# A change to a kernel

A Trainium2 kernel in raw Bass. Each change is traced through the code before it is run; then its result is given, and at the end why.

## The inputs

From the reference program:

~~~python
D_MODEL = 1024
BATCH = 1
SEQ = 512
DEPTH = 1
N_META = 16
BLOCK = 128
MLA_HEADS = 8
QK_NOPE = 64
QK_ROPE = 32
V_HEAD = 64
Q_LORA = 256
KV_LORA = 128
ROPE_THETA = 10000.0
MLA_WIDTH = MLA_HEADS * V_HEAD
CONV_CH = 512
CONV_K = 31
CONV_WIDTH = CONV_CH
MIX_WIDTH = MLA_WIDTH + CONV_WIDTH
IN_COLS = 2 * CONV_CH + Q_LORA + KV_LORA + QK_ROPE
N_KEYS = 128
N_EXPERTS = N_KEYS * N_KEYS
PEER_HEADS = 8
PEER_DK = 128
PEER_DK_HALF = PEER_DK // 2
PEER_TOPK = 16
PEER_CHUNK = 128
NORM_EPS = 1e-6
DEPTH_2 = 2
N_A_LAYERS = DEPTH_2 // 2
N_B_LAYERS = DEPTH_2 - N_A_LAYERS
CONV_WIDTH_2 = 3
FFN_HIDDEN = -(-8 * D_MODEL // (3 * 256)) * 256
N_HEADS = 16
N_KV_GROUPS = 4
HEADS_PER_GROUP = N_HEADS // N_KV_GROUPS
HEAD_DIM = 64
L_CMP = 32
D_CMP = 16
L_SLC = 64
N_SEL = 16
WINDOW = 512
CMP_HIDDEN = 256
Q_BLOCK = 64
N_KV_SETS = 6
RMS_EPS = 1e-5
NEG_INF = -1e30
FORCE_BONUS = 1e4
_drawn_inputs = setup_inputs
def setup_inputs(seed=0):
    out = dict(first_inputs(seed))
    for name, value in second_inputs(seed + 1).items():
        if name != "x":
            out[name + "_2"] = value
    return out
def setup_inputs(seed=0):
    import zlib
    import numpy as np
    out = dict(_drawn_inputs(seed))
    spreads = {}
    factors = {'g_q': 3.397,
     'b_conv_ln': 3.054,
     'g_out_attn': 3.25,
     'g_out_conv': 3.24,
     'g_ffn_norm': 7.147,
     'kv_norm_2': 8.0,
     'cmp_pe_k_2': 22.827,
     'cmp_pe_v_2': 60.604,
     'b_norm_2': 8.0,
     'f_norm_2': 3.506}
    for name, (base, spread) in spreads.items():
        noise = np.random.default_rng([zlib.crc32(name.encode()), seed]).standard_normal(out[name].shape)
        drawn = base * np.exp(spread * noise) if base else spread * noise
        out[name] = __import__('jax').numpy.asarray(drawn.astype(out[name].dtype))
    for name, factor in factors.items():
        out[name] = (out[name] * factor).astype(out[name].dtype)
    return out
~~~

## The kernel

This version passes the check below. Parts that the changes do not touch are left out, as marked.

~~~python
from contextlib import ExitStack
import numpy as np
import concourse.bass as bass
from concourse import mybir
F32 = mybir.dt.float32
F32R = mybir.dt.float32r
F16 = mybir.dt.float16
BF16 = mybir.dt.bfloat16
U32 = mybir.dt.uint32
ALU = mybir.AluOpType
ACT = mybir.ActivationFunctionType
AX = mybir.AxisListType.X
P = 128
D = 1024
DT = D // P
SEQ = 512
NMETA = 16
# ... lines 18 to 20 left out
ST = SEQ // P
# ... lines 22 to 31 left out
NK = 128
PH = 8
# ... lines 34 to 37 left out
F = 2816
FT = F // P
NH = 16
NG = 4
HPG = NH // NG
HD = 64
LC = 32
DC = 16
NC = (SEQ - LC) // DC + 1
# ... lines 47 to 74 left out
        self.eng, self.sem, self.n = eng, sem, 0
# ... lines 76 to 86 left out
        sb = Lined(nc, ctx)
# ... lines 88 to 92 left out
        self.ident = sb("ident", [P, P])
# ... lines 94 to 105 left out
def weights(t):
    def gu(layer):
        return pieces(t["f_w_gu"][layer * 2 * FT * P:(layer + 1) * 2 * FT * P, :], 2 * FT, D)
    def down(layer):
        rows = pieces(t["f_w_down"][layer * DT * P:(layer + 1) * DT * P, :], DT, F)
        return [w[:, a * P:b * P] for w in rows for a, b in DOWN]
    front_tiles = {("ckv", 0): t["w_ckv"][:, :], ("krope", 0): t["w_krope"][:, :]}
    for name, where, n, cols in (("cq", "w_cq", 2, D), ("q", "w_uq", 4, 4 * P)):
# ... lines 114 to 130 left out
        self.kit, self.nc, self.name = kit, kit.nc, name
# ... lines 132 to 141 left out
    def sb(self, name, shape, dt=F32):
        return Lined(self.nc, self.ctx, f"{self.name}_")(name, shape, dt)
    def banks(self, n=8):
        return self.ctx.enter_context(self.nc.psum_tensor(f"{self.name}_psum", [P, n, 512], F32))
    def sem(self, name):
        self.sems.append(self.nc.alloc_semaphore(f"{self.name}_{name}"))
        return self.sems[-1]
class Feed:
# ... lines 150 to 153 left out
        self.hi = sb("w_hi", [P, self.SLOTS, D], F32R)
        self.lo = sb("w_lo", [P, self.SLOTS, D], F32R)
# ... lines 156 to 172 left out
    def round_to(self, act, m):
        for n in range(self.n_rounded, min(m, len(self.tiles))):
# ... lines 175 to 178 left out
            act.activation(self.hi[:, x, 0:c], self.buf[:, x, 0:c], ACT.Copy).then_inc(self.rounded, 1)
        self.n_rounded = max(self.n_rounded, min(m, len(self.tiles)))
    def split_to(self, eng, m):
        for n in range(self.n_split, min(m, len(self.tiles))):
# ... lines 183 to 187 left out
            eng.tensor_tensor(self.lo[:, x, 0:c], self.buf[:, x, 0:c], self.hi[:, x, 0:c].bitcast(F32),
                              ALU.subtract).then_inc(self.split, 1)
# ... lines 190 to 206 left out
def product(pe, out, w, x, start, stop):
    pe.matmul(out, w[0], x[0], start=start, stop=False)
    pe.matmul(out, w[0], x[1], start=False, stop=False)
    return pe.matmul(out, w[1], x[0], start=False, stop=stop)
# ... lines 211 to 213 left out
class SplitLinear:
    def __init__(self, st, slots, tiles, part, name="lin"):
        self.slots, self.tiles, self.ring = slots, tiles, part
        assert part.count >= len(tiles)
        self.index, self.place = {}, []
# ... lines 219 to 227 left out
    def run(self, pe, only=None):
        for n, x in enumerate(self.tiles):
# ... lines 230 to 239 left out
            if x["folds"] > 1:
                for fold in range(x["folds"]):
                    for i, k in enumerate(x["ks"]):
# ... lines 243 to 245 left out
                        pair = x["rhs"](k)[0]
# ... lines 247 to 272 left out
class Split:
    def __init__(self, hi, lo):
        self.hi, self.lo = hi, lo
    def pair(self, *at):
        return self.hi[at], self.lo[at]
    def write_hi(self, dve, at, src):
        return dve.tensor_copy(self.hi[at], src)
    def write_lo(self, dve, at, src):
        return dve.tensor_tensor(self.lo[at], src, self.hi[at].bitcast(F32), ALU.subtract)
    def write_all(self, dve, own, src, n, there):
        for k in range(n + 1):
            if k:
                own.wait()
            if k < n:
                own.step(self.write_hi(dve, (slice(None), k), src[:, k, :]))
            if k:
                self.write_lo(dve, (slice(None), k - 1), src[:, k - 1, :]).then_inc(there, 1)
# ... lines 290 to 294 left out
class Norm:
    def __init__(self, st, name, src, dst, n, width, eps, gain, ps, parts, need=None, bufs=None, split=None):
        self.kit = st.kit
        self.src, self.dst, self.n, self.eps, self.gain = src, dst, n, eps, gain
        self.ps, self.parts, self.need, self.dim, self.split = ps, parts, need, n * P, split
        self.width = width
# ... lines 301 to 311 left out
    def cols(self, x):
# ... lines 313 to 321 left out
    def squares(self, act):
        for j in range(self.n):
# ... lines 324 to 328 left out
            act.activation(self.sq[:, j % 2, :], self.src(j), ACT.Square).then_inc(self.squared, 1)
# ... lines 330 to 370 left out
class SumNorm(Norm):
# ... lines 372 to 375 left out
    def squares(self, act):
        for j in range(self.n):
            act.wait_ge(self.need[0], self.need[1](j))
            act.activation(self.sq[:, j, :], self.src(j), ACT.Square).then_inc(self.squared, 1)
# ... lines 380 to 390 left out
class Late:
    def __init__(self, st, name, src, n, eps, gain, ps, need=None, square_gain=None, like=None, bufs=None):
        self.kit, self.src, self.n, self.eps, self.gain = st.kit, src, n, eps, gain
        self.ps, self.need, self.square_gain = ps, need, square_gain
# ... lines 395 to 408 left out
        self.after = like
    def on_act(self, act, j0, j1):
        for j in range(j0, j1):
# ... lines 412 to 417 left out
            if self.square_gain is None:
                act.activation(self.sq[:, j % 2, :], self.src(j), ACT.Square).then_inc(self.squared, 1)
            else:
                act.activation(self.sq[:, j % 2, :], self.src(j), ACT.Square, scale=self.square_gain(j)).then_inc(self.squared, 1)
# ... lines 422 to 435 left out
    def high_on_act(self, act, to, j0=0, j1=None):
        for j in range(j0, self.n if j1 is None else j1):
            if self.need is not None:
                act.wait_ge(self.need[0], self.need[1](j))
            act.activation(to.hi[:, j, :], self.src(j), ACT.Copy, scale=self.gain(j)).then_inc(self.high, 1)
# ... lines 441 to 458 left out
class Conv:
    def __init__(self, kit, src, acc):
        self.kit, self.src, self.acc = kit, src, acc
# ... lines 462 to 465 left out
    def run(self, dve, own, m, there=CT):
        for _ in range(m):
# ... lines 468 to 472 left out
            src, acc = self.src[:, c, NMETA + k:NMETA + k + SEQ], self.acc[:, c, :]
# ... lines 474 to 489 left out
def front(kit, out):
    nc, t = kit.nc, kit.t
    with Stage(kit, "front") as st:
        ps = st.banks()
        hn = out["hn"]
        conv_in, conv = out["conv_in"], out["conv"]
        rows = st.sb("rows", [P, 4, T1])
# ... lines 497 to 505 left out
        gains_in, side = st.sem("gains_loaded"), st.sem("side_loaded")
# ... lines 507 to 539 left out
        with nc.Block() as block:
            @block.sync
            def _(sp):
# ... lines 543 to 549 left out
                sp.dma_start(cos[:, :], t["c_cos"]).then_inc(side, 16)
                sp.dma_start(sin[:, :], t["c_sin"]).then_inc(side, 16)
                sp.dma_start(wkv[:, :], t["w_ukv"]).then_inc(side, 16)
                sp.dma_start(kit.ident[:, :], t["c_ident"]).then_inc(side, 16)
                sp.dma_start(kit.tri[:, :], t["c_tri2"]).then_inc(side, 16)
                lin.ring.load_to(sp, len(tiles) + 3)
            @block.tensor
            def _(pe):
                def keys(c):
                    if c == 0:
                        pe.wait_ge(kn.out, 1)
                        pe.wait_ge(qn.var, 1)
                        pe.wait_ge(side, 80)
# ... lines 563 to 568 left out
                def vals(j):
                    pe.wait_ge(kv_free, HEADS // 2 if j < 2 else HEADS // 2 + j - 1)
                    lo, m = (NMETA + j * P, P) if j < ST else (0, NMETA)
# ... lines 572 to 589 left out
            def _(act):
# ... lines 591 to 594 left out
                for key in order:
# ... lines 596 to 623 left out
                    for what, c in beside.get(key, ()):
                        if what == "kv":
                            act.wait_ge(kv_done, c + 1)
                            for e in range(2):
                                act.activation(two(out["kT"][0:NOPE, 2 * c + e, :]),
                                               ps[e * NOPE:(e + 1) * NOPE, 6:8, 0:HT], ACT.Copy).then_inc(act_steps, 1)
# ... lines 630 to 632 left out
                        else:
                            act.wait_ge(kv_done, HEADS // 2 + c + 1)
                            m = P if c < ST else NMETA
                            act.activation(out["v"][0:m, c, :], ps[0:m, 6 + c % 2, :], ACT.Copy).then_inc(kv_free, 1)
# ... lines 637 to 644 left out
            def _(dve):
                own = Count(dve, own_sem)
                dve.wait_ge(gains_in, 16)
                for j in range(DT + 1):
# ... lines 649 to 653 left out
                    if j:
                        dve.scalar_tensor_tensor(out=hn.lo[:, j - 1, :], in0=kit.hT[:, j - 1, :],
                                                 scalar=kit.gain("g_mix_norm", j - 1), in1=hn.hi[:, j - 1, :].bitcast(F32),
                                                 op0=ALU.mult, op1=ALU.subtract).then_inc(mix.out, 1)
# ... lines 658 to 662 left out
                for key in order:
# ... lines 664 to 702 left out
                    elif kind == "krope":
                        slot, free = lin.arrived(dve, key)
                        dve.wait_ge(side, 80)
# ... lines 706 to 729 left out
class Attention:
    def __init__(self, st, items, s_slots, pt_slots, o_slots, pcols, flush, lag=2):
        self.items, self.st = items, st
        self.ident = st.kit.ident
        self.S, self.PT, self.O, self.flush = s_slots, pt_slots, o_slots, flush
        self.lag = lag
        self.R = lag + 2
# ... lines 737 to 747 left out
    def on_pe(self, pe, between=None, ahead=None):
        it, s, n_items = self.items, self.s, len(self.items)
        for n in range(n_items + self.lag + 1):
            if n < n_items:
# ... lines 752 to 757 left out
                mm.then_inc(s["scored"], 1)
            if ahead is not None:
                ahead(n)
            if self.lag <= n < n_items + self.lag:
# ... lines 762 to 770 left out
                mm.then_inc(s["turned"], 1)
            if n >= self.lag + 1:
# ... lines 773 to 778 left out
                pt = self.pts[:, m % 3, :]
# ... lines 780 to 785 left out
    def on_act(self, act, between=None):
        it, s, n_items = self.items, self.s, len(self.items)
        for n in range(n_items + self.lag + 1):
            if n < n_items:
                x = it[n]
                act.wait_ge(s["maxed"], n + 1)
                if n >= self.R:
                    act.wait_ge(s["turned"], n - self.R + 1)
# ... lines 794 to 796 left out
            if 0 <= n - 1 < n_items:
# ... lines 798 to 800 left out
                act.activation(pr, pr, ACT.Copy, scale=self.rl[:, m % 4:m % 4 + 1]).then_inc(s["scaled"], 1)
            if self.lag <= n < n_items + self.lag:
                m = n - self.lag
                x = it[m]
                act.wait_ge(s["turned"], m + 1)
# ... lines 806 to 828 left out
    def on_dve(self, dve, between=None):
# ... lines 830 to 832 left out
        for n in range(n_items + self.lag + 3):
            m = n - back
            if n < n_items:
                x = it[n]
                S = self.S[n % len(self.S)]
                dve.wait_ge(s["scored"], n + 1)
# ... lines 839 to 848 left out
            if n < n_items:
                cn = slice(n % 4, n % 4 + 1)
                dve.wait_ge(own.sem, masked)
                dve.tensor_reduce(self.nm[:, cn], S[:, x["lo"]:x["hi"]], AX, ALU.min).then_inc(s["maxed"], 1)
            if between is not None:
                between(n)
def mla(kit, io):
    nc = kit.nc
    with Stage(kit, "mla") as st:
        ps = st.banks()
# ... lines 859 to 862 left out
        for hp in range(HEADS // 2):
            for j in range(ST):
                for h in (2 * hp, 2 * hp + 1):
                    keys = (j + 1) * P
                    items.append(dict(
                        q=io["qT"][:, h, j * P:(j + 1) * P],
                        ks=[(io["kT"][:, h, 0:NMETA], off), (io["kT"][:, h, NMETA:NMETA + keys], 512)],
                        lo=off, hi=512 + keys, mask=(512 + j * P, kit.tri[:, :]),
# ... lines 871 to 873 left out
                        bank=hp, start=True, stop=True))
# ... lines 875 to 897 left out
        with nc.Block() as block:
# ... lines 899 to 948 left out
            def _(dve):
                own, taps = Count(dve, own_sem), Count(dve, conv_sem)
                conv.new_stage()
                def centre():
                    dve.wait_ge(ln_sum, 1)
                    own.link(dve.tensor_scalar(mu[:, :], ps[:, 6, :], 1.0 / CC, None, ALU.mult))
                    for c in range(CT):
                        dve.tensor_tensor(acc[:, c, :], acc[:, c, :], mu[:, :], ALU.subtract).then_inc(centred, 1)
# ... lines 957 to 992 left out
def peer(kit, io):
# ... lines 994 to 996 left out
    with Stage(kit, "peer") as st:
        ps = st.banks()
        xn, idx4, gate4 = io["xn"], io["idx"], io["gate"]
        base = nc.sbuf_base
# ... lines 1001 to 1003 left out
        keys = at("keys", 0, [P, PH, NK])
# ... lines 1005 to 1046 left out
        rows = nc.alloc_sbuf_tensor_at("peer_token_rows", [P, D], F32, offset=G_at)
# ... lines 1048 to 1070 left out
        scored = st.sem("scored")
# ... lines 1072 to 1076 left out
        turned = st.sem("turned")
# ... lines 1078 to 1106 left out
        PAIRS = (0, 2, 6)
# ... lines 1108 to 1147 left out
        with nc.Block() as block:
            @block.sync
            def _(sp):
                sp.dma_start(keys[:, :, :], t["peer_keys"].rearrange("p (h n) -> p h n", h=PH)).then_inc(keys_in, 16)
# ... lines 1152 to 1166 left out
                for c in range(NK + 1):
# ... lines 1168 to 1172 left out
                    if c == TURN + 3:
                        sp.wait_ge(experts_known, 2)
                        sp.wait_ge(rows_copied, 1)
                        for x in groups:
                            n, t0 = x["n"], x["first"] - (SEQ - P)
                            for e in range(x["rep"]):
                                sp.dma_start(x["mine"][e * n:(e + 1) * n, :, :],
                                             chosen[t0:t0 + n, :, e * n:(e + 1) * n]).then_inc(spread, 16)
                                sp.dma_start(x["row"][e * n:(e + 1) * n, :], rows[t0:t0 + n, :]).then_inc(spread, 16)
# ... lines 1182 to 1220 left out
            def _(pe):
# ... lines 1222 to 1231 left out
                def score(r, half):
# ... lines 1233 to 1236 left out
                    for h in range(PH):
                        lo = half * (P // 2)
# ... lines 1239 to 1241 left out
                    mm.then_inc(scored, 1)
                def turn(j):
# ... lines 1244 to 1248 left out
                    mm.then_inc(turned, 1)
# ... lines 1250 to 1311 left out
            def _(act):
                act.activation(an.sq[:, 0, :], an.src(CT - 1), ACT.Square).then_inc(an.squared, 1)
                for k in ORDER:
                    g = kit.gain("g_out_attn", k) if k < CT else 1.0
                    act.activation(mix.hi[:, k, :], io["mixT"][:, k, :], ACT.Copy, scale=g).then_inc(mix_high, 1)
# ... lines 1317 to 1326 left out
                def keep_scores(j, half):
                    act.wait_ge(scored, 2 * j + half + 1)
                    if j:
                        act.wait_ge(s_used, j)
                    for i in range(2):
                        act.activation(sc[:, :, :].rearrange("p (h a) n -> p h a n", a=2)[:, 4 * i:4 * i + 4, half, :],
                                       ps[:, 4 + i, :].rearrange("p (h n) -> p h n", h=4), ACT.Copy).then_inc(s_copied, 1)
                def keep_gates(b):
# ... lines 1335 to 1337 left out
                    for i in range(PER):
                        m = PER * b + i
                        act.wait_ge(gated, m + 1)
                        act.activation(Gs[:, s % 2, :, at0 + 4 * i:at0 + 4 * i + 4],
                                       ps[:, 2 + m % 2, :].rearrange("p (t n) -> p n t", n=NK), ACT.Copy).then_inc(gcopied, 1)
# ... lines 1343 to 1347 left out
                for c in range(NK):
# ... lines 1349 to 1353 left out
                    if c == 2:
                        act.activation(unit[:, :], kit.ident[:, :], ACT.Copy).then_inc(unit_made, 1)
# ... lines 1356 to 1371 left out
            def _(dve):
# ... lines 1373 to 1380 left out
                for n in range(DT):
                    lin.ring.done_by(dve, n + 1)
                    bank, x = PAIRS[n % 3], otmp[:, n % 2, :]
                    own.link(dve.tensor_tensor(x, ps[:, bank + 1, :], an.rs[:, :], ALU.mult))
                    dve.tensor_tensor(x, x, ps[:, bank, :], ALU.add).then_inc(o_free, 1)
# ... lines 1386 to 1444 left out
                for r, j in enumerate(ROUTE):
# ... lines 1446 to 1500 left out
                    dve.tensor_tensor(tops[:, :, :], tops[:, :, :], tot[:, :].unsqueeze(2).to_broadcast([P, PH, TOPK]),
                                      ALU.subtract).then_inc(shifted, 1)
# ... lines 1503 to 1547 left out
                    dve.wait_ge(turned, r + 1)
# ... lines 1549 to 1554 left out
                    dve.tensor_tensor(gate4[:, 1, :, :], fourfold(2), gate4[:, 0, :, :], ALU.subtract).then_inc(taken, 1)
# ... lines 1556 to 1561 left out
                dve.wait_ge(turned, ST)
# ... lines 1563 to 1625 left out
def short(kit):
    nc, t = kit.nc, kit.t
    with Stage(kit, "short") as st:
        ps = st.banks()
# ... lines 1630 to 1651 left out
        with nc.Block() as block:
# ... lines 1653 to 1674 left out
            def _(act):
# ... lines 1676 to 1687 left out
                for i in range(DT):
# ... lines 1689 to 1691 left out
                    act.activation(cbuf[:, i % 2, :], slot[:, 0, :], ACT.Copy).then_inc(copied, 1)
# ... lines 1693 to 1740 left out
def ffn(kit, layer, final=None):
    nc, t = kit.nc, kit.t
    with Stage(kit, f"ffn{layer}") as st:
        ps = st.banks()
# ... lines 1745 to 1841 left out
def nsa_in(kit, io):
    nc, t = kit.nc, kit.t
    with Stage(kit, "nsain") as st:
        ps = st.banks()
# ... lines 1846 to 1856 left out
        side = st.sem("side_loaded")
# ... lines 1858 to 1898 left out
        with nc.Block() as block:
            @block.sync
            def _(sp):
                lin.ring.load_to(sp, 3)
                sp.dma_start(w1[:, :, :], t["cmp_w1"][0:P, :].rearrange("p (m c) -> p m c", c=CH)).then_inc(w1_in[0], 16)
                sp.dma_start(w2[:, :, :, :], t["cmp_w2"].rearrange("p (a c n) -> p a c n", a=2, c=2)).then_inc(side, 16)
                sp.dma_start(pe2[:, :, :], t["cmp_pe"].rearrange("p (a l) -> p a l", a=2)).then_inc(side, 16)
                for h in range(NH):
                    sp.dma_start(io["qT"][HD:HD + 2, h, :], t["c_qrows"][2 * h:2 * h + 2, :]).then_inc(side, 16)
                for g in range(NG):
                    for b in range(2):
                        sp.dma_start(io["kT"][HD:HD + 2, b, g, :], t["c_krows"]).then_inc(side, 16)
                sp.dma_start(io["kc"][HD:HD + 2, :, :], t["c_crows"].rearrange("r (g n) -> r g n", g=NG)).then_inc(side, 16)
                sp.dma_start(io["tri"][:, :], t["c_tri2"]).then_inc(side, 16)
                sp.dma_start(io["vis"][:, :, :, :], t["c_vis"].rearrange("p (a j n) -> p a j n", a=2, j=ST)).then_inc(side, 16)
# ... lines 1914 to 1916 left out
            def _(pe):
# ... lines 1918 to 1928 left out
                def kept_keys():
                    pe.wait_ge(vcopied, ST)
                    pe.wait_ge(side, n_side)
# ... lines 1932 to 1935 left out
                def kept_values():
                    pe.wait_ge(hid_silu, 2 + 2 * HPG)
# ... lines 1938 to 1964 left out
            def _(act):
# ... lines 1966 to 1977 left out
                for c in range(2):
                    act.activation(hid[:, c, :], ps[:, 6 + c, 0:NG * NC], ACT.Silu).then_inc(hid_silu, 1)
# ... lines 1980 to 1985 left out
                def value(j):
                    act.activation(io["v"][:, j, :], ps[:, 4 + j, :], ACT.Copy, scale=rs_tok[:, j:j + 1]).then_inc(vcopied, 1)
# ... lines 1988 to 1990 left out
                for j in range(DT):
                    act.activation(hn.hi[:, j, :], kit.real(j), ACT.Copy, scale=kit.gain("b_norm_2", j)).then_inc(b_high, 1)
# ... lines 1993 to 2001 left out
                for n in range(DT):
                    rounding(lin, act, ("q", n))
                    if n == 0:
                        act.wait_ge(c_done, 1)
                        act.activation(io["kc"][0:HD, :, :].rearrange("p g n -> p (g n)"), ps[0:HD, 5, 0:NG * NC],
                                       ACT.Copy).then_inc(c_copied, 1)
                    if n == 1:
                        act.wait_ge(c_done, 2)
                        act.activation(io["vc"][:, :], ps[:, 5, 0:NG * HD], ACT.Copy).then_inc(c_copied, 1)
# ... lines 2011 to 2014 left out
                    if n in (2, 3):
                        for b, g in [(n - 2, g) for g in range(NG)]:
                            act.activation(k2.hi[:, b, g, :], io["kT"][:, b, g, :], ACT.Copy).then_inc(kv_high, 1)
                    if n == 4:
                        for j in range(ST):
                            if j == 0:
                                act.wait_ge(vcopied, ST)
                            act.activation(v2.hi[:, j, :], io["v"][:, j, :], ACT.Copy).then_inc(kv_high, 1)
# ... lines 2023 to 2025 left out
            def _(dve):
# ... lines 2027 to 2032 left out
                dve.wait_ge(side, n_side)
# ... lines 2034 to 2062 left out
                for j in range(DT):
                    dve.wait_ge(b_high, j + 1)
                    dve.scalar_tensor_tensor(out=hn.lo[:, j, :], in0=kit.real(j), scalar=kit.gain("b_norm_2", j),
                                             in1=hn.hi[:, j, :].bitcast(F32), op0=ALU.mult, op1=ALU.subtract).then_inc(b_out, 1)
                for n in range(DT):
# ... lines 2068 to 2074 left out
                    if n in (2, 3):
                        for b, g in [(n - 2, g) for g in range(NG)]:
                            dve.wait_ge(kv_high, b * NG + g + 1)
                            k2.write_lo(dve, (slice(None), b, g), io["kT"][:, b, g, :]).then_inc(kv_low, 1)
                    if n == 4:
                        for j in range(ST):
                            dve.wait_ge(kv_high, 2 * NG + j + 1)
                            v2.write_lo(dve, (slice(None), j), io["v"][:, j, :]).then_inc(kv_low, 1)
                dve.wait_ge(kv_low, 2 * NG + ST)
SEGMENTS = ([(0, 3, 0)], [(0, 2, 0), (0, 0, 384)], [(0, 1, 0), (1, 1, 256)], [(1, 2, 0), (1, 0, 384)], [(1, 3, 0)])
TURNS = ([(0, j, 0) for j in range(ST)], [(0, 1, 1), (0, 2, 1), (0, 3, 1), (0, 3, 3)],
         [(0, 2, 2), (0, 3, 2), (1, 2, 2), (1, 3, 2)], [(1, j, 0) for j in range(ST)],
         [(1, 1, 1), (1, 2, 1), (1, 3, 1), (1, 3, 3)])
SUMS = ([(0, 0, 0, 0)], [(0, 1, 1, 0), (0, 3, 3, 384)], [(0, 2, 2, 0), (1, 2, 2, 256)], [(1, 0, 0, 0)],
# ... lines 2089 to 2094 stand in the diff
        ps = st.banks()
        q = io["qT"]
        R = HD + 2
        out_tiles = kit.part("nsaout")
        places = [kit.feed.at + (3 * part + (out_tiles.first + x) % 3) * 4 * D for x in range(3) for part in range(3)]
        q2 = Split(HeadPairs([nc.alloc_sbuf_tensor_at(f"nsa_q_hi{i}", [R, 2, SEQ], F32R, offset=places[i])
# ... lines 2101 to 2107 stand in the diff
        vis = st.sb("vis", [P, ST, HPG * KC], F32R)
        mask4 = st.sb("mask4", [P, HPG])
# ... lines 2110 to 2116 stand in the diff
        least_c, sums_c, over_c = (st.sb(n, [P, ST * HPG]) for n in ("least_c", "sums_c", "over_c"))
        vis_in, mask_in = st.sem("vis_loaded"), st.sem("mask_loaded")
        hi_made, lo_first, lo_rest = st.sem("hi_made"), st.sem("lo_first"), st.sem("lo_rest")
        vc_made, gates_cut = st.sem("vc_made"), st.sem("gates_cut")
        scored, maxed, subbed = st.sem("scored"), st.sem("maxed"), st.sem("subbed")
        exped, exped_c = st.sem("exped"), st.sem("exped_c")
# ... lines 2123 to 2136 stand in the diff
        ones = [0 if h is None else 1 for g, h, i in units]
# ... lines 2138 to 2144 stand in the diff
            return (j + 1) * P
        def source(h, b, j, i):
            for a, parts in enumerate(SEGMENTS):
                for b0, j0, col in parts:
                    if (b0, j0) == (b, j):
                        return (plain_to[place[(h, a)]] - 1) % PR, col + i * P
        def prepared(g):
            return [(q[:, h, :], q2, (slice(None), h)) for h in range(g * HPG, (g + 1) * HPG)]
        n_prep = len(prepared(0))
        with nc.Block() as block:
            @block.sync
            def _(sp):
                sp.dma_start(probs_c[:, :], t["c_vis32"]).then_inc(vis_in, 16)
                sp.dma_start(mask4[:, :], t["c_mask4"]).then_inc(mask_in, 16)
                sp.wait_ge(scored, place_c[NG - 1])
                out_tiles.load_to(sp, 2)
            @block.tensor
            def _(pe):
                def ready(g):
                    if g == 0:
                        pe.wait_ge(lo_first, n_first + n_prep)
                    else:
                        pe.wait_ge(lo_rest, n_prep * g)
                def score(n):
                    g, h, i = units[n]
# ... lines 2170 to 2188 stand in the diff
                            mm = product(pe, bank[:, col:col + n_keys], q2.pair(slice(None), h, slice(j * P, (j + 1) * P)),
                                         k2.pair(slice(None), b, g, slice(0, n_keys)), True, True)
# ... lines 2191 to 2199 stand in the diff
                            mm = pe.transpose(bank[:, j * P:(j + 1) * P], probs_c[:, j * P:(j + 1) * P], kit.ident[:, :])
                    else:
                        pe.wait_ge(scaled, segs_to[place[(h, 2 if i < 2 else 4)]])
                        for e, (b, j, kb) in enumerate(TURNS[i]):
                            slot, col = source(h, b, j, kb)
                            mm = pe.transpose(bank[:, e * P:(e + 1) * P], probs[:, slot, col:col + P], kit.ident[:, :])
                    mm.then_inc(turned, 1)
                def add(n):
                    g, h, i = units[n]
# ... lines 2209 to 2215 stand in the diff
                        if h == 0:
                            pe.wait_ge(vc_made, 2 * HPG)
                        product(pe, bank, vc2.pair(slice(None), h % HPG, slice(g * HD, (g + 1) * HD)),
                                ptc.pair(slice(None)), True, False)
                    x = (plain_to[n] - 1) % XS
                    for b, kb, j, col in SUMS[i]:
                        c = slice((b * NG + g) * HD, (b * NG + g + 1) * HD)
                        width = SEQ - j * P
                        mm = product(pe, bank[:, j * P:], v2.pair(slice(None), kb, c), pt.pair(slice(None), x, slice(col, col + width)),
                                     False, i == NK5 - 1 and kb == ST - 1)
                    mm.then_inc(summed, 1)
                for s in range(n_units + PVL):
                    if s < n_units:
                        score(s)
                    if 0 <= s - TL_ < n_units:
                        turn(s - TL_)
                    if 0 <= s - PVL < n_units:
                        add(s - PVL)
            @block.scalar
# ... lines 2235 to 2241 stand in the diff
                act.wait_ge(vis_in, 16)
                act.activation(vis[:, :, :].rearrange("p j n -> p (j n)"), probs_c[:, :], ACT.Copy).then_inc(hi_made, 1)
                for s in range(n_units + TL_ + 4):
                    if s == n_units:
# ... lines 2246 to 2259 stand in the diff
                                c = slice(col, col + keys_of(j))
# ... lines 2261 to 2278 stand in the diff
                        act.wait_ge(summed, plain_to[n])
                        act.activation(io["attnT"][(h % 2) * HD:(h % 2 + 1) * HD, h // 2, :], ps[0:HD, SB + TB + h % 2, :],
                                       ACT.Copy).then_inc(flushed, 1)
                    if s < n_units and units[s][0] + 1 < NG:
                        after = s - place_c[units[s][0]] - 4
                        if 0 <= after < n_prep:
                            high(*prepared(units[s][0] + 1)[after])
            @block.gpsimd
# ... lines 2287 to 2293 stand in the diff
                            x = probs_c[:, :].rearrange("p (a k) -> p a k", k=KC)
                            pool.tensor_tensor(x, x, over_c[:, :].unsqueeze(2).to_broadcast([P, ST * HPG, KC]), ALU.mult)\
                                .then_inc(scaled, 1)
                        else:
                            m = plain_to[n] - 1
                            pool.wait_ge(turned_over, exps_to[n])
                            for e, (b, j, col) in enumerate(SEGMENTS[i]):
                                x = probs[:, m % PR, col:col + keys_of(j)]
                                pool.tensor_scalar(x, x, over[:, n % 4, e:e + 1],
                                                   io["gate"][:, j, 3 * h + 1 + b:3 * h + 2 + b], ALU.mult, ALU.mult)\
                                    .then_inc(scaled, 1)
                    if s < n_units and units[s][0] + 1 < NG:
                        g = units[s][0] + 1
                        after = s - place_c[g - 1] - 5
                        if 0 <= after < n_prep:
                            src, to, at = prepared(g)[after]
                            pool.wait_ge(hi_made, 3 + n_prep * g + after + 1)
                            pool.tensor_tensor(to.lo[at], src, to.hi[at].bitcast(F32), ALU.subtract).then_inc(lo_rest, 1)
                out_tiles.split_to(pool, 2)
# ... lines 2313 to 2324 stand in the diff
                    to.write_lo(dve, at, src).then_inc(lo_first, 1)
                dve.wait_ge(hi_made, 3 + n_prep)
                dve.nop().then_inc(lo_first, 2)
                for j in range(ST):
                    gates = io["gate"][:, j, 0:3 * NH:3]
# ... lines 2330 to 2340 stand in the diff
                                          least_c[:, :].unsqueeze(2).to_broadcast([P, ST * HPG, KC]), ALU.subtract)\
                            .then_inc(subbed, 1)
                        return
                    if n >= 4 and exps_to[n - 4]:
                        dve.wait_ge(exped, exps_to[n - 4])
                    for e, (b, j, col) in enumerate(SEGMENTS[i]):
                        x = S[:, col:col + keys_of(j)]
                        dve.tensor_tensor_reduce(out=x, in0=x, in1=wide[:, SEQ - keys_of(j):], scale=1.0, scalar=3e38,
# ... lines 2349 to 2354 stand in the diff
                            dve.wait_ge(gates_cut, ST)
                        else:
                            dve.wait_ge(scaled, segs_to[place_c[g - 1]])
                        own.link(dve.tensor_reduce(sums_c[:, :], probs_c[:, :].rearrange("p (a k) -> p a k", k=KC), AX, ALU.add))
                        own.link(dve.reciprocal(sums_c[:, :], sums_c[:, :]))
                        gates = io["gate"][:, :, 3 * HPG * g:3 * HPG * (g + 1):3]
                        dve.tensor_tensor(over_c[:, :].rearrange("p (j a) -> p j a", a=HPG),
                                          sums_c[:, :].rearrange("p (j a) -> p j a", a=HPG), gates, ALU.mult)\
                            .then_inc(over_c_made, 1)
                        return
                    dve.wait_ge(exped, exps_to[n])
                    if n >= 4:
                        dve.wait_ge(scaled, segs_to[n - 4])
                    w = exps[n]
# ... lines 2369 to 2376 stand in the diff
                        pt.write_lo(dve, (slice(None), (plain_to[n] - 1) % XS), src).then_inc(pt_lo, 1)
                for s in range(n_units + TL_ + 2):
                    if s < n_units:
                        reduce(s)
                    if s == 1:
                        dve.wait_ge(mask_in, 16)
                        for a in range(HPG):
                            own.link(dve.tensor_scalar(vc2.hi[:, a, :], io["vc"][:, :], mask4[:, a:a + 1], None, ALU.mult))
                            dve.nop().then_inc(vc_made, 1)
                            dve.scalar_tensor_tensor(out=vc2.lo[:, a, :], in0=io["vc"][:, :], scalar=mask4[:, a:a + 1],
                                                     in1=vc2.hi[:, a, :].bitcast(F32), op0=ALU.mult, op1=ALU.subtract)\
                                .then_inc(vc_made, 1)
                    if 0 <= s - 1 < n_units:
# ... lines 2390 to 2395 left out
        ps = st.banks()
# ... lines 2397 to 2426 left out
        kit = Kit(nc, t, ctx)
# ... lines 2428 to 2488 left out
        ffn(kit, 1, final=out)
# ... lines 2490 to 2586 left out
~~~

## The check

Each version is built for the chip and then run in the instruction-level simulator with its race detector on. The run must end, and the outputs must be finite and agree with the reference within bounds. A version can fail by a data race, a semaphore race, a deadlock, NaN or inf, wrong values, a read of memory that it has not written, or a refusal by the build. The simulator fills memory that was never written with NaN and refuses most reads of bytes that still belong to an earlier tile.

## Change 1, to the kernel above

~~~diff
--- before.py
+++ after.py
@@ -2089,6 +2089,7 @@
         [(1, 1, 1, 0), (1, 3, 3, 384)])
 NK5 = len(SEGMENTS)
 KC = 32
+KEYS = "keys"
 def nsa(kit, io):
     nc, t = kit.nc, kit.t
     with Stage(kit, "nsa") as st:
@@ -2101,7 +2102,8 @@
                               for i in range(NH // 2)]),
                    nc.alloc_sbuf_tensor_at("nsa_q_lo", [R, NH, SEQ], F32R, offset=io["qT_at"]))
         k2, v2 = io["k2"], io["v2"]
-        kc2 = Split(st.sb("kc_hi", [R, NG, KC], F32R), st.sb("kc_lo", [R, NG, KC], F32R))
+        kc2 = Split(st.sb("kc_hi", [R, NG + 1, P], F32R), st.sb("kc_lo", [R, NG + 1, P], F32R))
+        CAT = P - KC
         vc2 = Split(nc.alloc_sbuf_tensor_at("nsa_vc_hi", [P, HPG, NG * HD], F32R, offset=places[NH // 2]),
                     st.sb("vc_lo", [P, HPG, NG * HD], F32R))
         ident, wide = st.sb("ident", [P, P], F32R), st.sb("mask_wide", [P, SEQ], BF16)
@@ -2110,7 +2112,7 @@
         PR = 2 * NK5
         probs = st.sb("probs", [P, PR, SEQ])
         probs_c = st.sb("probs_c", [P, SEQ])
-        XS = 4
+        XS = 3
         pt = Split(st.sb("pt_hi", [P, XS, SEQ], F32R), st.sb("pt_lo", [P, XS, SEQ], F32R))
         ptc = Split(st.sb("ptc_hi", [P, SEQ], F32R), st.sb("ptc_lo", [P, SEQ], F32R))
         least, sums, over = (st.sb(n, [P, 4, 2]) for n in ("least", "sums", "over"))
@@ -2123,14 +2125,18 @@
         turned_over, over_c_made, scaled = st.sem("turned_over"), st.sem("over_c_made"), st.sem("scaled")
         turned, pt_hi, pt_lo = st.sem("turned"), st.sem("pt_hi"), st.sem("pt_lo")
         summed, flushed, own_sem = st.sem("summed"), st.sem("flushed"), st.sem("vector_steps")
-        units = []
+        keys_copied = st.sem("keys_copied")
+        units = [(0, None, KEYS)]
         for g in range(NG):
             units.append((g, None, None))
             units += [(g, g * HPG + a, i) for a in range(HPG) for i in range(NK5)]
+            if g + 1 < NG:
+                units.insert(len(units) - 2, (g + 1, None, KEYS))
         n_units = len(units)
+        turned_as = [sum(i != KEYS for g, h, i in units[:n + 1]) - 1 for n in range(n_units)]
         place = {(h, i): n for n, (g, h, i) in enumerate(units) if h is not None}
-        place_c = {g: n for n, (g, h, i) in enumerate(units) if h is None}
-        segs = [1 if h is None else len(SEGMENTS[i]) for g, h, i in units]
+        place_c = {g: n for n, (g, h, i) in enumerate(units) if h is None and i is None}
+        segs = [int(i is None) if h is None else len(SEGMENTS[i]) for g, h, i in units]
         segs_to = [sum(segs[:n + 1]) for n in range(n_units)]
         exps = [0 if h is None else len(SEGMENTS[i]) for g, h, i in units]
         exps_to = [sum(exps[:n + 1]) for n in range(n_units)]
@@ -2138,7 +2144,7 @@
         plain_to = [sum(ones[:n + 1]) for n in range(n_units)]
         maxes = exps
         maxes_to = [sum(maxes[:n + 1]) for n in range(n_units)]
-        n_first = 5
+        n_first = 7
         SB, TB = 3, 3
         TL_, PVL = 6, 8
         def keys_of(j):
@@ -2170,19 +2176,25 @@
                     bank = ps[:, n % SB, :]
                     if n >= SB:
                         m = n - SB
-                        if units[m][1] is None:
+                        if units[m][2] == KEYS:
+                            pe.wait_ge(keys_copied, units[m][0] + 1)
+                        elif units[m][1] is None:
                             pe.wait_ge(subbed, units[m][0] + 1)
                         else:
                             pe.wait_ge(exped, exps_to[m])
-                    if h is None:
+                    if i == KEYS:
                         ready(g)
+                        for a in range(HPG):
+                            window = slice(g * P + CAT - a * KC, (g + 1) * P + CAT - a * KC)
+                            mm = product(pe, bank, (kc2.hi[:, :, :].rearrange("r g n -> r (g n)")[:, window],
+                                                        kc2.lo[:, :, :].rearrange("r g n -> r (g n)")[:, window]), q2.pair(slice(None), g * HPG + a),
+                                         a == 0, a == HPG - 1)
+                    elif h is None:
+                        pe.wait_ge(keys_copied, g + 1)
                         pe.matmul(bank, ident[:, :], vis[:, :, :].rearrange("p j n -> p (j n)"), start=True, stop=False)
                         for j in range(ST):
-                            rows = slice(j * P, (j + 1) * P)
-                            for a in range(HPG):
-                                c = (j * HPG + a) * KC
-                                mm = product(pe, bank[:, c:c + KC], q2.pair(slice(None), g * HPG + a, rows),
-                                             kc2.pair(slice(None), g), False, (j, a) == (ST - 1, HPG - 1))
+                            c = slice(j * P, (j + 1) * P)
+                            mm = pe.matmul(bank[:, c], probs_c[:, c], kit.ident[:, :], start=False, stop=(j == ST - 1))
                     else:
                         for b, j, col in SEGMENTS[i]:
                             n_keys = keys_of(j)
@@ -2191,9 +2203,12 @@
                     mm.then_inc(scored, 1)
                 def turn(n):
                     g, h, i = units[n]
-                    bank = ps[:, SB + n % TB, :]
-                    if n >= TB:
-                        pe.wait_ge(pt_lo, n - TB + 1)
+                    if i == KEYS:
+                        return
+                    x = turned_as[n]
+                    bank = ps[:, SB + x % TB, :]
+                    if x >= TB:
+                        pe.wait_ge(pt_lo, x - TB + 1)
                     if h is None:
                         pe.wait_ge(scaled, segs_to[n])
                         for j in range(ST):
@@ -2209,7 +2224,7 @@
                     if h is None:
                         return
                     bank = ps[0:HD, SB + TB + h % 2, :]
-                    pe.wait_ge(pt_lo, n + 1)
+                    pe.wait_ge(pt_lo, turned_as[n] + 1)
                     if i == 0:
                         if h >= 2:
                             pe.wait_ge(flushed, h - 1)
@@ -2235,7 +2250,7 @@
             def _(act):
                 def high(src, to, at):
                     act.activation(to.hi[at], src, ACT.Copy).then_inc(hi_made, 1)
-                act.activation(kc2.hi[:, :, 0:NC], io["kc"][:, :, :], ACT.Copy).then_inc(hi_made, 1)
+                act.activation(kc2.hi[:, 0:NG, CAT:CAT + NC], io["kc"][:, :, :], ACT.Copy).then_inc(hi_made, 1)
                 for x in prepared(0)[:HPG]:
                     high(*x)
                 act.activation(ident[:, :], kit.ident[:, :], ACT.Copy).then_inc(hi_made, 1)
@@ -2246,14 +2261,19 @@
                         out_tiles.round_to(act, 2)
                     if s < n_units:
                         g, h, i = units[s]
-                        if h is None:
+                        if i == KEYS:
+                            act.wait_ge(scored, s + 1)
+                            if g:
+                                act.wait_ge(turned, turned_as[place_c[g - 1]] + 1)
+                            act.activation(probs_c[:, :], ps[:, s % SB, :], ACT.Copy).then_inc(keys_copied, 1)
+                        elif h is None:
                             act.wait_ge(subbed, g + 1)
                             act.activation(probs_c[:, :], probs_c[:, :], ACT.Exp, scale=-1.0).then_inc(exped_c, 1)
                         else:
                             m = plain_to[s] - 1
                             act.wait_ge(maxed, maxes_to[s])
                             if h >= 2:
-                                act.wait_ge(turned, place[(h - 2, NK5 - 1)] + 1)
+                                act.wait_ge(turned, turned_as[place[(h - 2, NK5 - 1)]] + 1)
                             if s >= 4 and exps_to[s - 4]:
                                 act.wait_ge(turned_over, exps_to[s - 4])
                             for e, (b, j, col) in enumerate(SEGMENTS[i]):
@@ -2261,18 +2281,18 @@
                                 act.activation(probs[:, m % PR, c], ps[:, s % SB, c], ACT.Exp, bias=least[:, s % 4, e:e + 1],
                                                scale=-1.0, accum_out=sums[:, s % 4, e:e + 1]).then_inc(exped, 1)
                     n = s - TL_
-                    if 0 <= n < n_units:
+                    if 0 <= n < n_units and units[n][2] != KEYS:
                         g, h, i = units[n]
-                        act.wait_ge(turned, n + 1)
+                        act.wait_ge(turned, turned_as[n] + 1)
                         if h is None:
                             if g:
                                 act.wait_ge(summed, plain_to[place[(g * HPG - 1, 0)]])
-                            act.activation(ptc.hi[:, :], ps[:, SB + n % TB, :], ACT.Copy).then_inc(pt_hi, 1)
+                            act.activation(ptc.hi[:, :], ps[:, SB + turned_as[n] % TB, :], ACT.Copy).then_inc(pt_hi, 1)
                         else:
                             m = plain_to[n] - 1
                             if m >= XS:
                                 act.wait_ge(summed, m - XS + 1)
-                            act.activation(pt.hi[:, m % XS, :], ps[:, SB + n % TB, :], ACT.Copy).then_inc(pt_hi, 1)
+                            act.activation(pt.hi[:, m % XS, :], ps[:, SB + turned_as[n] % TB, :], ACT.Copy).then_inc(pt_hi, 1)
                     n = s - PVL - 1
                     if 0 <= n < n_units and units[n][2] == NK5 - 1:
                         h = units[n][1]
@@ -2287,7 +2307,7 @@
             def _(pool):
                 for s in range(n_units + 2):
                     n = s - 1
-                    if 0 <= n < n_units:
+                    if 0 <= n < n_units and units[n][2] != KEYS:
                         g, h, i = units[n]
                         if h is None:
                             pool.wait_ge(over_c_made, g + 1)
@@ -2313,12 +2333,15 @@
             @block.vector
             def _(dve):
                 own = Count(dve, own_sem)
-                dve.tensor_scalar(kc2.hi[:, :, NC:KC], io["kc"][:, :, 0:1], 0.0, None, ALU.mult).then_inc(lo_first, 1)
-                dve.tensor_scalar(kc2.lo[:, :, NC:KC], io["kc"][:, :, 0:1], 0.0, None, ALU.mult).then_inc(lo_first, 1)
+                for side in (kc2.hi, kc2.lo):
+                    for rows, cols in ((NG + 1, slice(0, CAT)), (NG, slice(CAT + NC, P))):
+                        width = cols.stop - cols.start
+                        dve.tensor_scalar(side[:, 0:rows, cols], kit.ident[0:R, 0:width].unsqueeze(1).to_broadcast([R, rows, width]), 0.0, None,
+                                          ALU.mult).then_inc(lo_first, 1)
                 own.link(dve.memset(wide[:, 0:SEQ - P], 0.0))
                 own.link(dve.tensor_copy(wide[:, SEQ - P:], io["tri"][:, :]))
                 dve.wait_ge(hi_made, 1)
-                dve.tensor_tensor(kc2.lo[:, :, 0:NC], io["kc"][:, :, :], kc2.hi[:, :, 0:NC].bitcast(F32), ALU.subtract)\
+                dve.tensor_tensor(kc2.lo[:, 0:NG, CAT:CAT + NC], io["kc"][:, :, :], kc2.hi[:, 0:NG, CAT:CAT + NC].bitcast(F32), ALU.subtract)\
                     .then_inc(lo_first, 1)
                 for x, (src, to, at) in enumerate(prepared(0)):
                     dve.wait_ge(hi_made, x + 2)
@@ -2330,11 +2353,13 @@
                     dve.tensor_scalar(gates, gates, io["vis"][:, 1, j, 0:1], None, ALU.mult).then_inc(gates_cut, 1)
                 def reduce(n):
                     g, h, i = units[n]
+                    if i == KEYS:
+                        return
                     dve.wait_ge(scored, n + 1)
                     S = ps[:, n % SB, :]
                     if h is None:
                         if g:
-                            dve.wait_ge(turned, place_c[g - 1] + 1)
+                            dve.wait_ge(turned, turned_as[place_c[g - 1]] + 1)
                         S4 = S.rearrange("p (a k) -> p a k", k=KC)
                         own.link(dve.tensor_reduce(least_c[:, :], S4, AX, ALU.min))
                         dve.tensor_tensor(probs_c[:, :].rearrange("p (a k) -> p a k", k=KC), S4,
@@ -2349,6 +2374,8 @@
                                                  op0=ALU.add, op1=ALU.min, accum_out=least[:, n % 4, e:e + 1]).then_inc(maxed, 1)
                 def invert(n):
                     g, h, i = units[n]
+                    if i == KEYS:
+                        return
                     if h is None:
                         dve.wait_ge(exped_c, g + 1)
                         if g == 0:
@@ -2369,8 +2396,10 @@
                     dve.reciprocal(over[:, n % 4, 0:w], sums[:, n % 4, 0:w]).then_inc(turned_over, w)
                 def low(n):
                     g, h, i = units[n]
-                    dve.wait_ge(pt_hi, n + 1)
-                    src = ps[:, SB + n % TB, :]
+                    if i == KEYS:
+                        return
+                    dve.wait_ge(pt_hi, turned_as[n] + 1)
+                    src = ps[:, SB + turned_as[n] % TB, :]
                     if h is None:
                         ptc.write_lo(dve, (slice(None),), src).then_inc(pt_lo, 1)
                     else:
~~~

### Trace

1. Hunks in order.
 - The constant `KEYS` is added.
 - `kc2` hi/lo grow from [66,4,32] to [66,5,128], with `CAT`=96. `XS` goes 4→3, which changes the slots of `pt`.
 - A new semaphore `keys_copied` and new KEYS units are added, with `turned_as` and altered `place_c` and `segs`.
 - `n_first` goes 5→7.
 - PE `score`: a KEYS product into bank n%3. The None unit now multiplies `probs_c` by `kit.ident`.
 - PE `turn` and `add` count by `turned_as`.
 - ACT: `kc2.hi` goes to columns 96..126, PSUM is copied to `probs_c` for KEYS, and waits are renumbered.
 - Pool skips KEYS.
 - DVE: four zero writes of `kc2`, a lo write at the new columns, and KEYS skipped in `reduce`, `invert` and `low`.

2. Space. Each `kc2` half grows from 4·32·4=512 to 5·128·4=2560 bytes per partition, +4096 for both. `pt_hi` and `pt_lo` each lose one slot of 512·4=2048 bytes, −4096. The net is 0, so no new space is needed.

3. Unit list. units[0]=KEYS0, 1=main0, 2..21 plain. `insert(len(units) - 2, ...)` with len 22 puts KEYS1 at 20, and plain i=3,4 of head 3 move to 21 and 22. Main1=23, KEYS2=42, main2=45, KEYS3=64, main3=67, plain 68..87, n_units=88. `segs` is 0 for KEYS (`int(i is None)`) and 1 for a main unit. `place_c` excludes KEYS. `turned_as[1]`=0, `turned_as[19]`=18, `turned_as[21]`=19: dense over the units that turn.

4. Is `kc2` fully written where it is read? The window for (g,a) is columns g·128+96−32a, 128 wide.
 - g=0,a=0: 96..223, which is group 0's data at offset 0, then group 1's columns 0..95.
 - g=1,a=3: 128..255, data at offset 96.
 - g=3,a=0: 480..607, ending in group 4 columns 0..95.
 The DVE loop zeroes rows 0:5, columns 0:96, and rows 0:4, columns 127:128. Columns 96..126 of groups 0..3 come from ACT (hi) and DVE (lo). Group 4 columns 96..127 stay unwritten, but no window reaches index 608. The zeros are `kit.ident` (finite) times 0.0, with 66 partitions and shapes [66,5,96] and [66,4,1]. The step closes.

5. `lo_first`. Four zero writes, one kc lo, four q lo and 2 on the nop make 11. `ready(0)` waits for `n_first + n_prep`=7+4=11. The nop is preceded by `wait_ge(hi_made, 3 + n_prep)`=7, and ACT gives kc 1, q 4, ident 1, vis 1 = 7. The nop's early increment cannot stand in for a data write, because 11 needs all nine data writes.

6. Algebra. KEYS has stationary [66,128] and moving [66,512]. Output partition is 32a+k, column is the query, and the other three heads add zero. The flags are start at a==0 and stop at a==3, over one 2 KiB bank. The copy lands in `probs_c` as [(a,k), query]. The main unit then does `pe.matmul(bank[:, c], probs_c[:, c], kit.ident[:, :], start=False...)`: out[t, j·128+32a+k]=score, the layout that `S4` with k=KC reads. The `vis` matmul starts the whole bank, so its bits are set and the four later writes add, as the Trainium skill's PSUM page states. Both operands are fp32, and products with 0 and 1 keep finite scores. Key 31 is 0 as before. The three-term product keeps the hi·hi, hi·lo and lo·hi terms with operands swapped. `q2.pair(slice(None), head)` uses the same two-part index that `prepared` already passes to `to.hi[at]`.

7. Is `probs_c` overwritten too early? At s=0 ACT waits `scored`≥1. PE got there through `ready(0)`, which follows the vis copy that read `probs_c`. For g=1 at s=20 ACT waits `scored`≥21 and `turned`≥`turned_as[1]+1`=1, after main0's transposes. Those waited `scaled`, which follows Pool's multiply, which followed `over_c_made` after DVE's sum. Every older reader is ordered. Next, PE main1 waits `keys_copied`≥2. DVE's subtract into `probs_c` waits `scored`≥24, after the four PE reads. ACT's Exp waits `subbed`. The step closes.

8. PSUM score banks. KEYS0 uses bank 0 and score(3) waits `keys_copied`≥1. KEYS1 uses bank 2: before it PE waits `exped` at `exps_to[17]`, and score(23) waits `keys_copied`≥2. Main1 in bank 2 is released by `subbed`≥2 at score(26). DVE never touches a KEYS bank. No collision.

9. Turn banks. `turn` uses 3+x%3 with a wait of `pt_lo`≥x−2. ACT and DVE read the same `turned_as[n] % TB`. `turned`, `pt_hi` and `pt_lo` are each incremented once per non-KEYS unit. For n=21: x=19, bank 4, `pt_lo`≥17 means x=16 is evacuated, the last user of bank 4. Good.

10. Does `XS`=3 deadlock or race? ACT at step s writes plain m (n=s−6) after `summed`≥m−2, meaning plain m−3 is added. In a contiguous stretch that is PE's add(n−3), in PE step s−1. That step needs ACT's exps of unit s−4 for score(s−1). Its turn(s−7) needs the scaling of at most unit s−4 with a KEYS in between (turn(19) needs unit 22 scaled). Its add(s−9) needs `pt_hi` from ACT step s−3. All are earlier ACT steps. For s=25, n=19, m=17: `summed`≥15, add of unit 16 at PE step 24, needing nothing from ACT step 25. The exact DVE step of `low` is left out, but the range `n_units + TL_ + 2` allows at most s−7, where low(s−9) falls at DVE step s−2, needing ACT step s−3. No cycle. DVE writes lo only after `pt_hi`, so its slot is free too, and `add` reads `(plain_to[n] - 1) % XS`, the same index.

11. Flush. An add with i=0 waits `flushed`≥h−1. Head h−2's flush is at ACT step place(h−2,4)+9, at most place(h,0)+3. The slot wait depending on that add is at place(h,0)+3+6 or, with a KEYS in between, one step later. Earlier, so no cycle.

12. Earlier need of the next group's q. `ready(1)` at s=20 wants `lo_rest`≥4. Pool makes those at s=6..9 and ACT's hi at s=5..8. At s=20, `units[s][0]+1`=2 gives after=20−23−4<0, so there are no duplicate preparations. For g=2, ACT runs s=27..30, before KEYS2 at 42. `hi_made` for g=1 is 3+4+after+1=8..11, matching ACT. At s=64, g+1=4 is excluded.

13. Feed reuse. SP waits `scored`≥67, so units 0..66 are scored, all heads through 11. The two loads go to the buf slots of x=0,1, holding heads 0,1 and 6,7. Rounding and splitting come later and reach heads 2,3,8,9,4,5,10,11. Group 3's heads sit at places[6] and [7], untouched.

14. Small rings. `least`, `sums` and `over` use n%4 and waits at n−4. A KEYS entry leaves its slot unused and its prefix count flat, so the next wait still covers the last user. ACT's probs wait for h=2 becomes `turned_as[place[(0,4)]]+1`=6, for main0 and five plain units, which frees slots 0..4 of ten.

15. Weighing. No count, window or ordering fails. The riskiest new access is ACT writing raw scores into `probs_c` at KEYS while the former group could still be turning. It is closed by `act.wait_ge(turned, turned_as[place_c[g - 1]] + 1)`. The second is the shorter `pt` ring, closed by `summed`≥m−XS+1. The forecast is a pass, with the remaining doubt in the left-out `HeadPairs` and `low` call lines.

Verdict before the run: it passes the check (chance of passing: 88 in 100).

### Result

The version passed the check.

## Why change 1 passed

A near version was refused by the build:

~~~text
AssertionError: ran out of SBUF while allocating tensor nsa_pt_lo (dt.float32r[128, 4, 512]); need 8192B, have 8160B (base=221184, top=229344)
  line 2511, in build_program: nsa(kit, io)
  line 2116, in nsa: pt = Split(st.sb("pt_hi", [P, XS, SEQ], F32R), st.sb("pt_lo", [P, XS, SEQ], F32R))
  line 143, in sb: return Lined(self.nc, self.ctx, f"{self.name}_")(name, shape, dt)
  line 67, in __call__: made = self.ctx.enter_context(self.nc.sbuf_tensor(self.prefix + name, shape, dt))
~~~

From that version to this one (the hunks that bear on the fault; one other is left out):

~~~diff
--- before.py
+++ after.py
@@ -2103,5 +2103,5 @@
                    nc.alloc_sbuf_tensor_at("nsa_q_lo", [R, NH, SEQ], F32R, offset=io["qT_at"]))
         k2, v2 = io["k2"], io["v2"]
-        kc2 = Split(st.sb("kc_hi", [R, NG, 2 * P - KC], F32R), st.sb("kc_lo", [R, NG, 2 * P - KC], F32R))
+        kc2 = Split(st.sb("kc_hi", [R, NG + 1, P], F32R), st.sb("kc_lo", [R, NG + 1, P], F32R))
         CAT = P - KC
         vc2 = Split(nc.alloc_sbuf_tensor_at("nsa_vc_hi", [P, HPG, NG * HD], F32R, offset=places[NH // 2]),
@@ -2113,5 +2113,5 @@
         probs = st.sb("probs", [P, PR, SEQ])
         probs_c = st.sb("probs_c", [P, SEQ])
-        XS = 4
+        XS = 3
         pt = Split(st.sb("pt_hi", [P, XS, SEQ], F32R), st.sb("pt_lo", [P, XS, SEQ], F32R))
         ptc = Split(st.sb("ptc_hi", [P, SEQ], F32R), st.sb("ptc_lo", [P, SEQ], F32R))
@@ -2186,6 +2186,7 @@
                         ready(g)
                         for a in range(HPG):
-                            window = slice(CAT - a * KC, CAT - a * KC + P)
-                            mm = product(pe, bank, kc2.pair(slice(None), g, window), q2.pair(slice(None), g * HPG + a),
+                            window = slice(g * P + CAT - a * KC, (g + 1) * P + CAT - a * KC)
+                            mm = product(pe, bank, (kc2.hi[:, :, :].rearrange("r g n -> r (g n)")[:, window],
+                                                        kc2.lo[:, :, :].rearrange("r g n -> r (g n)")[:, window]), q2.pair(slice(None), g * HPG + a),
                                          a == 0, a == HPG - 1)
                     elif h is None:
@@ -2334,12 +2335,12 @@
                 own = Count(dve, own_sem)
                 for side in (kc2.hi, kc2.lo):
-                    for cols in (slice(0, CAT), slice(CAT + NC, 2 * P - KC)):
+                    for rows, cols in ((NG + 1, slice(0, CAT)), (NG, slice(CAT + NC, P))):
                         width = cols.stop - cols.start
-                        dve.tensor_scalar(side[:, :, cols], kit.ident[0:R, 0:width].unsqueeze(1).to_broadcast([R, NG, width]), 0.0, None,
+                        dve.tensor_scalar(side[:, 0:rows, cols], kit.ident[0:R, 0:width].unsqueeze(1).to_broadcast([R, rows, width]), 0.0, None,
                                           ALU.mult).then_inc(lo_first, 1)
                 own.link(dve.memset(wide[:, 0:SEQ - P], 0.0))
                 own.link(dve.tensor_copy(wide[:, SEQ - P:], io["tri"][:, :]))
                 dve.wait_ge(hi_made, 1)
-                dve.tensor_tensor(kc2.lo[:, :, CAT:CAT + NC], io["kc"][:, :, :], kc2.hi[:, :, CAT:CAT + NC].bitcast(F32), ALU.subtract)\
+                dve.tensor_tensor(kc2.lo[:, 0:NG, CAT:CAT + NC], io["kc"][:, :, :], kc2.hi[:, 0:NG, CAT:CAT + NC].bitcast(F32), ALU.subtract)\
                     .then_inc(lo_first, 1)
                 for x, (src, to, at) in enumerate(prepared(0)):
~~~

SBUF space is the tightest point. Per partition, the near version's `kc_hi` and `kc_lo` were `[R, NG, 2 * P - KC]`, 4·224·4 = 3584 bytes each, with `XS = 4`. The message shows `nsa_pt_lo` needing 8192 bytes with 8160 left. It was 32 bytes short before `ptc_hi`, `ptc_lo` (4096) and the six small `least`/`sums`/`over` tensors were placed, so more than 4128 short in all.

The passing version stores `[R, NG + 1, P]`, 2560 bytes each, which saves 2048. `XS = 3` saves 4096. By the printed shapes neither is enough alone (not run), but together they save 6144. Against the kernel before the change the net is 0. The deciding rule is the allocator's capacity, given by the message.

The tighter layout is safe because each `window` overlaps only the next group's zero columns. `((NG + 1, slice(0, CAT)), (NG, slice(CAT + NC, P)))` writes those columns, including group 4's 0..95, and the last column read is 607. `ready(0)` holds PE until `lo_first` is 11.

The shorter ring is guarded by `act.wait_ge(summed, m - XS + 1)`. The add it waits for sits at least one PE step back and needs only earlier ACT steps.

On a chip. No chip run of this version is shown, and a pass in the simulator leaves that open.

The trace in hindsight. The forecast was right. Step 2 decided the space question: +4096 for `kc2` and −4096 for `pt` is exact. Steps 4, 5 and 10 close the window, the zero writes and the ring.

Step 10 has one false bound: "allows at most s−7". The loop's last step is 88+6+2−1 = 95 and the last unit is 87, so the range allows `low(s - 8)`. `low(s−9)` could then fall at DVE step s−1. It would still need only earlier ACT steps, so the conclusion stands.

Steps 10 and 15 rested partly on left-out lines: the call of `low`, and `HeadPairs`. The pass settles both doubts for the simulator only.

To carry over. When a scratch tensor in a nearly full SBUF is widened for shifted windows, add the growth of both halves in bytes against every tensor still to be allocated. If windows are then overlapped or a ring shortened to fit, check the last window's end and the ring's reuse wait.
